# A change to a kernel

A Trainium2 kernel in raw Bass. Each change is traced through the code before it is run; then its result is given, and at the end why.

## The inputs

From the reference program:

~~~python
D_MODEL = 1024
BATCH = 1
SEQ = 1024
DEPTH = 2
DEC_BATCH = 8
DEC_SEQ = 8
PAST_LEN = 8192
PAGE_SIZE = 128
N_MIXERS = 2
N_POOL_LAYERS = (DEPTH + 1) // 2
N_GLA_LAYERS = DEPTH // 2
EXPAND = 2
D_INNER = EXPAND * D_MODEL
POOL_WINDOWS = (2, 4, 8, 16)
N_POOL_GROUPS = len(POOL_WINDOWS)
POOL_GROUP = D_INNER // N_POOL_GROUPS
POOL_BUF = max(POOL_WINDOWS) - 1
GLA_HEADS = 4
GLA_DK = D_MODEL // 2
GLA_DV = D_INNER
GLA_HK = GLA_DK // GLA_HEADS
GLA_HV = GLA_DV // GLA_HEADS
GLA_RANK = 16
GLA_GATE_NORM = 16.0
GLA_CHUNK = 32
GLA_IN = 2 * GLA_DK + 2 * GLA_DV + GLA_RANK
EPS = 1e-6
F32 = jnp.float32
kernel_name = 'hybrid_pool_gla_adaln_step'
_drawn_inputs = setup_inputs
def setup_inputs(seed: int = 0) -> dict:
    key = jax.random.key(seed)
    ks = jax.random.split(key, 20)
    nrm = lambda k, s, sc: jax.random.normal(k, s, F32) * sc
    return {
        'x_prompt': nrm(ks[0], (BATCH, SEQ, D_MODEL), 1.0),
        'x_sample': nrm(ks[1], (DEC_BATCH, DEC_SEQ, D_MODEL), 1.0),
        'c_prompt': nrm(ks[2], (BATCH, D_MODEL), 1.0),
        'c_sample': nrm(ks[3], (DEC_BATCH, D_MODEL), 1.0),
        'state_pool': nrm(ks[4], (N_POOL_LAYERS, DEC_BATCH, POOL_BUF, D_INNER), 1.0),
        'state_gla': nrm(ks[5], (N_GLA_LAYERS, DEC_BATCH, GLA_HEADS, GLA_HK, GLA_HV), 1.0),
        'ada_w': nrm(ks[6], (DEPTH, D_MODEL, 3 * D_MODEL), 0.5 * D_MODEL ** -0.5),
        'ada_b': nrm(ks[7], (DEPTH, 3 * D_MODEL), 0.02),
        'norm_g': 1.0 + nrm(ks[8], (DEPTH, D_MODEL), 0.02),
        'pool_w_in': nrm(ks[9], (N_POOL_LAYERS, D_MODEL, 2 * D_INNER), D_MODEL ** -0.5),
        'pool_w_grp': nrm(ks[10], (N_POOL_LAYERS, N_POOL_GROUPS, POOL_GROUP, POOL_GROUP), POOL_GROUP ** -0.5),
        'pool_scale': 1.0 + nrm(ks[11], (N_POOL_LAYERS, D_INNER), 0.02),
        'pool_w_out': nrm(ks[12], (N_POOL_LAYERS, D_INNER, D_MODEL), D_INNER ** -0.5),
        'gla_w_in': nrm(ks[13], (N_GLA_LAYERS, D_MODEL, GLA_IN), D_MODEL ** -0.5),
        'gla_w_gate_up': nrm(ks[14], (N_GLA_LAYERS, GLA_RANK, GLA_DK), GLA_RANK ** -0.5),
        'gla_b_gate': nrm(ks[15], (N_GLA_LAYERS, GLA_DK), 0.1),
        'gla_norm_g': 1.0 + nrm(ks[16], (N_GLA_LAYERS, GLA_DV), 0.02),
        'gla_w_out': nrm(ks[17], (N_GLA_LAYERS, GLA_DV, D_MODEL), GLA_DV ** -0.5),
        'final_g': 1.0 + nrm(ks[18], (D_MODEL,), 0.02),
    }
def setup_inputs(seed=0):
    import zlib
    import numpy as np
    out = dict(_drawn_inputs(seed))
    spreads = {}
    factors = {'pool_scale': 8.0, 'gla_norm_g': 8.0, 'final_g': 2.896}
    for name, (base, spread) in spreads.items():
        noise = np.random.default_rng([zlib.crc32(name.encode()), seed]).standard_normal(out[name].shape)
        drawn = base * np.exp(spread * noise) if base else spread * noise
        out[name] = __import__('jax').numpy.asarray(drawn.astype(out[name].dtype))
    for name, factor in factors.items():
        out[name] = (out[name] * factor).astype(out[name].dtype)
    return out
~~~

## The kernel

This version passes the check below. Parts that the changes do not touch are left out, as marked.

~~~python
import concourse.bass as bass
from concourse import mybir
from contextlib import ExitStack
P = 128
D = 1024
DI = 2048
KD = D // P
NG = 4
GW = DI // NG
KG = GW // P
TP = 1024
NB = 8
TS = 8
NS = NB * TS
T = TP + NS
BUF = 15
SEG = BUF + TS
WE = BUF + TP + NB * SEG
SE0 = BUF + TP
RANK = 16
CH = 32
SUP = 4 * CH
# ... lines 23 to 28 stand in the diff
NVEC = 108
POOL_PLAN = [("U0", 1, "0"), ("U1", 1, "1"), ("U2", 1, "0"), ("U3", 1, "1"), ("Z0", 1, "0"),
             ("G01", 1, "10"), ("G23", 1, "10"), ("Z1", 1, "1"), ("Z2", 1, "0"), ("Z3", 1, "1"),
             ("O01", 1, "01"), ("O23", 1, "01"), ("O45", 1, "01"), ("O67", 1, "01")]
GLA_PLAN = [("Q", 1, "0"), ("K", 1, "1"), ("LG", 0, "0"), ("V0", 1, "1"), ("V1", 1, "0"), ("VT0", 0, "1"),
            ("V2", 1, "0"), ("VT1", 0, "1"), ("V3", 1, "0"), ("VT2", 0, "1"), ("VT3", 0, "1"),
            ("Z0", 1, "0"), ("Z1", 1, "0"), ("Z2", 1, "0"), ("ATT", 0, "1"), ("Z3", 1, "0"), ("NRM", 0, "1"),
            ("O01", 1, "01"), ("O23", 1, "01"), ("O45", 1, "01"), ("O67", 1, "01")]
FILL_START, FILL_STEP = 7, 2
MINIS = 11
class Plan:
    def __init__(self, rows):
        self.unit, self.slot, self.names, self.after = {}, {}, [], []
        self.set, self.place, self.in_set = [], [], [0, 0]
        for name, slots, sets in rows:
            self.unit[name] = len(self.set)
            for c in sets:
                self.set.append(int(c))
                self.place.append(self.in_set[int(c)])
                self.in_set[int(c)] += 1
            if slots:
                self.slot[name] = len(self.names)
                self.names.append(name)
                self.after.append(len(self.set))
        self.units, self.slots = len(self.set), len(self.names)
def trunk(nc, x_prompt, x_sample, c_prompt, c_sample, state_pool, state_gla, ada_w, ada_b, norm_g,
          pool_w_in, pool_w_grp, pool_scale, pool_w_out, gla_w_in, gla_w_gate_up, gla_b_gate,
          gla_norm_g, gla_w_out, final_g, y_prompt, y_sample, new_pool_prompt, new_gla_prompt,
          new_pool_sample, new_gla_sample):
    f32, f32r, i8 = mybir.dt.float32, mybir.dt.float32r, mybir.dt.int8
    ACT, ALU = mybir.ActivationFunctionType, mybir.AluOpType
    ds = bass.ds
    PP, GP = Plan(POOL_PLAN), Plan(GLA_PLAN)
    ctx = ExitStack()
    with ctx:
        def sb(name, shape, dt=f32, stack=ctx):
            return stack.enter_context(nc.sbuf_tensor(name, shape, dt))
        ident = sb("ident", [P, P])
        ones = sb("ones", [P, P])
        causal = sb("causal", [P, P], i8)
        causal_s = sb("causal_s", [P, NS], i8)
# ... lines 70 to 76 stand in the diff
        gs_tmp = sb("gs_tmp", [P, NS])
        xT = sb("xT", [P, KD, T])
        oT = sb("oT", [P, KG, T])
        stage = sb("stage", [P, 2, 1024])
        w_hi = sb("w_hi", [P, 2, 1024], f32r)
        w_lo = sb("w_lo", [P, 2, 1024], f32r)
        G = sb("G", [P, WE + 1])
        PQ = sb("PQ", [P, 2 * (T + NS) + 364])
        SZ = sb("SZ", [P, T])
        early = ExitStack()
        ada_stage = sb("ada_stage", [P, KD, P], stack=early)
# ... lines 88 to 97 stand in the diff
        w_gl_hi = sb("w_gl_hi", [P, KD, RANK], f32r, stack=low_rank)
        w_gl_lo = sb("w_gl_lo", [P, KD, RANK], f32r, stack=low_rank)
        low_rank.close()
        S = sb("S", [P, GW])
        qd = sb("qd", [P, SUP])
        qs = sb("qs", [P, SUP])
        ks = sb("ks", [P, SUP])
        ksT = sb("ksT", [P, 2, P])
        att = sb("att", [P, 2, SUP])
        att_s = sb("att_s", [P, NS])
        att_hl = sb("att_hl", [P, 2, NS], f32r)
        ksm = sb("ksm", [P, 2, P], f32r)
# ... lines 110 to 115 stand in the diff
        start.close()
        end = ExitStack()
        y_rows = sb("y_rows", [P, NSUP + 1, D], stack=end)
        g_rows = sb("g_rows", [P, D], stack=end)
        squares = sb("squares", [P, D], stack=end)
        y_sum = sb("y_sum", [P, NSUP + 1], stack=end)
        y_rms = sb("y_rms", [P, NSUP + 1], stack=end)
        end.close()
        h_hi = sb("h_hi", [P, KD, T], f32r)
        h_lo = sb("h_lo", [P, KD, T], f32r)
        heads = ExitStack()
        qT = sb("qT", [P, T], stack=heads)
        kT = sb("kT", [P, T], stack=heads)
        L = sb("L", [P, T], stack=heads)
        Kp = sb("Kp", [P, 4, SUP], stack=heads)
        qd_s = sb("qd_s", [P, NS], stack=heads)
        ki_s = sb("ki_s", [P, NS], stack=heads)
        ks_s = sb("ks_s", [P, NS], stack=heads)
        ksT_s = sb("ksT_s", [P, P], stack=heads)
        v = sb("v", [P, NSUP, GW], stack=heads)
        v_s = sb("v_s", [P, GW], f32r, stack=heads)
        heads.close()
        start = ExitStack()
        ada0_gate = sb("ada0_gate", [P, 2, KD, 512], stack=start)
        start.close()
        between = ExitStack()
        sq_all = sb("sq_all", [P, KD, T], stack=between)
        between.close()
        a_hi = sb("a_hi", [P, KG, T], f32r)
        a_lo = sb("a_lo", [P, KG, T], f32r)
        s1 = PQ[:, 0:WE]
        s2 = PQ[:, 1300:1300 + WE]
        vT = [PQ[:, 0:T + NS], PQ[:, T + NS:2 * (T + NS)]]
        szT = [PQ[:, 0:T], PQ[:, T:2 * T], SZ[:], PQ[:, 0:T]]
        scaled = [SZ[:], PQ[:, T:2 * T]]
        sqo = [G[:, i * GW:(i + 1) * GW] for i in range(2)]
        rms_diag = G[:, 0:T]
        rms_row = G[:, 0:T]
        sqx = [PQ[:, i * 364:(i + 1) * 364] for i in range(4)]
        ht = [PQ[:, (4 + i) * 364:(5 + i) * 364] for i in range(2)]
        hto = [PQ[:, 6 * 364:7 * 364], G[:, KD * NS:KD * NS + 364]]
        hs = G[:, 0:KD * NS].rearrange("p (k t) -> p k t", k=KD)
        xrow = [G[:, 0:D], PQ[:, 0:D], PQ[:, 1300:1300 + D], SZ[:, 0:D], stage[:, 0, :]] + \
               [oT[:, i, 0:D] for i in range(KG)]
# ... lines 160 to 166 stand in the diff
        ps = [psA, psB]
        psX = ctx.enter_context(nc.psum_tensor("psX", [P, 2, 512], f32))
        X = [psX[:, i, :] for i in range(2)]
        ps_y = [psA[:, 0:2, :], psB[:, 0:2, :], psX[:, :, :]]
        def sem(name):
            return ctx.enter_context(nc.semaphore(name))
        c_loaded, vec_loaded, consts_ready = sem("c_loaded"), sem("vec_loaded"), sem("consts_ready")
        x_loaded = [sem(f"x_loaded{i}") for i in range(NSUP + 1)]
        ada0_loaded = [sem(f"ada0_loaded{i}") for i in range(6)]
        cT_done, vT_done, cs_ready, vec_ready = sem("cT_done"), sem("vecT_done"), sem("cs_ready"), sem("vec_ready")
        xT_done, xT_ready = sem("xT_done"), sem("xT_ready")
        mod_done, mod_ready, gate_ready = sem("mod_done"), sem("mod_ready"), sem("gate_ready")
        mod_rows_done, mod_rows_out = sem("mod_rows_done"), sem("mod_rows_out")
        sq_last_ready = sem("sq_last_ready")
        sq_ready, ss_done, std_ready, rstd_ready = sem("sq_ready"), sem("ss_done"), sem("std_ready"), sem("rstd_ready")
        ht_ready, hhi_ready, h_ready, hs_ready, hshi_ready = (sem("ht_ready"), sem("hhi_ready"), sem("h_ready"),
                                                              sem("hs_ready"), sem("hshi_ready"))
        hfull_ready, h_odd_ready = sem("hfull_ready"), sem("h_odd_ready")
        x_final = sem("x_final")
# ... lines 186 to 198 left out
        ada_loaded, mini_done, mini_free = sem("ada_loaded"), sem("mini_done"), sem("mini_free")
# ... lines 200 to 231 left out
        def split_slot(lay, plan, eng, g, j):
# ... lines 233 to 235 left out
            nc.scalar.activation(w_hi[:, j % 2, :], stage[:, j % 2, :], ACT.Copy).then_inc(lay.hi_done, 1)
# ... lines 237 to 242 left out
        def root(act, r, t):
            n0, w = NT[t]
            act.wait_ge(ss_done, 24 * r + 8 * t + 8)
            nc.scalar.activation(rstd[:, n0:n0 + w], ps[1][:, t, 0:w], ACT.Sqrt, bias=eps[:, 0:1],
                                 scale=1.0 / D).then_inc(std_ready, 1)
# ... lines 248 to 264 left out
        def norm_sums(pe, r):
            i = 0
            for t, (n0, w) in enumerate(NT):
                for k in range(KD):
# ... lines 269 to 272 left out
                    src = sq_all[:, k, n0:n0 + w] if r else sqx[i % 4][:, 0:w]
                    nc.tensor.matmul(ps[1][:, t, 0:w], ones[:], src, start=(k == 0),
# ... lines 275 to 283 left out
        def h_vector(dve, r, mod, before):
# ... lines 285 to 299 left out
            for i in range(0, 24, 2):
                if i in before:
                    before[i]()
                if i == 16:
                    a_s = mod[:, 8:16, 1:NC_].unsqueeze(3).broadcast_to([P, KD, NB, TS])
                    sh_s = mod[:, 0:8, 1:NC_].unsqueeze(3).broadcast_to([P, KD, NB, TS])
                    r_s = rstd[:, TP:T].rearrange("p (b t) -> p b t", b=NB).unsqueeze(1).broadcast_to([P, KD, NB, TS])
# ... lines 307 to 328 left out
        def h_scalar(act, r, mod, before):
            for i, (t, k) in enumerate(h_order[r]):
# ... lines 331 to 334 left out
                src = (hto if k % 2 else ht)[(i // 2) % 2][:, 0:w]
                nc.scalar.activation(h_hi[:, k, n0:n0 + w], src, ACT.Identity,
                                     bias=mod[:, k, 0:1]).then_inc(hhi_ready, 1)
                if k % 2:
                    act.wait_ge(hhi_ready, 24 * r + i + 1)
                    nc.scalar.activation(src, src, ACT.Identity, bias=mod[:, k, 0:1]).then_inc(hfull_ready, 1)
            act.wait_ge(hs_ready, 3 * r + 3)
            nc.scalar.activation(h_hi[:, :, TP:T], hs, ACT.Copy).then_inc(hshi_ready, 1)
        def mod_finish(dve, r, mod, k0, k1):
            g_b = vecT[:, V_NG + 8 * r + k0:V_NG + 8 * r + k1].unsqueeze(2).broadcast_to([P, k1 - k0, NC_])
# ... lines 345 to 382 left out
        def add_branch(dve, lay, plan, g, name, mod, chain):
            for half in range(2):
                m = int(name[1]) + half
                u = plan.unit[name] + half
                src = ps[plan.set[u]]
                dve.wait_ge(lay.unit_done, units(plan, g, u + 1))
                nc.vector.tensor_tensor(gs_tmp[:].rearrange("p (b t) -> p b t", b=NB),
                                        src[:, 2, N2P:N2P + NS].rearrange("p (b t) -> p b t", b=NB),
                                        mod[:, 16 + m, 1:NC_].unsqueeze(2).broadcast_to([P, NB, TS]),
                                        ALU.mult).then_inc(chain_v, 1)
                chain[0] += 1
                for t, n0, _, w in token_parts():
                    last = nc.vector.scalar_tensor_tensor(
                        out=xT[:, m, n0:n0 + w], in0=src[:, t, 0:w], scalar=mod[:, 16 + m, 0:1],
# ... lines 397 to 402 left out
        def gate_tile(dve, lay, plan, g, i, chain):
            u = plan.unit[f"Z{i}"]
            dve.wait_ge(lay.evac[plan.set[u]], evacs(plan, g, u))
            nc.vector.tensor_tensor(oT[:, i, :], oT[:, i, :], SZ[:], ALU.mult).then_inc(chain_v, 1)
            chain[0] += 1
            dve.wait_ge(chain_v, chain[0])
            nc.vector.tensor_copy(a_hi[:, i, :], oT[:, i, :]).then_inc(chain_v, 1)
            chain[0] += 1
            dve.wait_ge(chain_v, chain[0])
            nc.vector.tensor_tensor(a_lo[:, i, :], oT[:, i, :], a_hi[:, i, :].bitcast(f32),
                                    ALU.subtract).then_inc(lay.act_ready, 1)
            dve.wait_ge(lay.act_ready, g * KG + i + 1)
        def add_head(dve, g, name, chain):
            for half in range(2):
                m = int(name[1]) + half
                u = GP.unit[name] + half
                src, row = ps[GP.set[u]], scaled[half]
                dve.wait_ge(L1.unit_done, units(GP, g, u + 1))
                nc.vector.tensor_tensor(row[:, TP:T].rearrange("p (b t) -> p b t", b=NB),
                                        src[:, 2, N2P:N2P + NS].rearrange("p (b t) -> p b t", b=NB),
                                        mods[1][:, 16 + m, 1:NC_].unsqueeze(2).broadcast_to([P, NB, TS]),
                                        ALU.mult).then_inc(chain_v, 1)
                chain[0] += 1
                for t, n0, _, w in token_parts():
                    last = nc.vector.scalar_tensor_tensor(
                        out=row[:, n0:n0 + w], in0=src[:, t, 0:w], scalar=mods[1][:, 16 + m, 0:1],
# ... lines 429 to 435 left out
        def silu_out(act, lay, plan, g, i):
# ... lines 437 to 440 left out
            for t, (n0, w) in enumerate(NT):
                last = nc.scalar.activation(SZ[:, n0:n0 + w], ps[plan.set[u]][:, t, 0:w], ACT.Silu)
# ... lines 443 to 452 left out
        def _(sp):
            sp.dma_start(c_rows[0:1, :], c_prompt).then_inc(c_loaded, 16)
            sp.dma_start(c_rows[1:NC_, :], c_sample).then_inc(c_loaded, 16)
            for lo, src in ((V_ADAB, ada_b.rearrange("l (m p) -> (l m) p", p=P)),
# ... lines 457 to 461 left out
                sp.dma_start(vec_rows[lo:lo + src.shape[0], :], src).then_inc(vec_loaded, 16)
            for s in range(NSUP + 1):
                n = P if s < NSUP else NS
                src = x_prompt[0, s * P:(s + 1) * P, :] if s < NSUP else x_sample.rearrange("b t n -> (b t) n")
                sp.dma_start(xrow[s][0:n, :], src).then_inc(x_loaded[s], 16)
# ... lines 467 to 469 left out
            sp.dma_start(new_pool_sample[0, :, 0:BUF - TS, :], state_pool[0, :, TS:BUF, :]).then_inc(copied, 16)
            with sp.Fori(0, NG) as g:
                def load(j):
# ... lines 473 to 476 left out
                    if name[0] in "UZ":
                        src = w_in0[:, :, ds(g * GW + (DI if name[0] == "Z" else 0) + i * P, P)]
                        dst = dst.rearrange("p (k n) -> p k n", k=KD)
                    else:
                        src = (w_grp if name[0] == "G" else w_out0)[:, ds(g * KG, KG), i * P:(i + 2) * P]
                        dst = dst.rearrange("p (k n) -> p k n", k=KG)
                    sp.dma_start(dst, src).then_inc(L0.w_loaded[j % 2], 16)
                def load_ada(a, minis):
                    wait_apart(sp, mini_done, g * MINIS + minis + 1)
                    sp.dma_start(ada_stage[:], ada_v[1][:, :, ds(g * 6 * P + a * P, P)]).then_inc(ada_loaded, 16)
# ... lines 487 to 505 left out
            with sp.Fori(0, NG) as g:
# ... lines 507 to 519 left out
                def load(j):
# ... lines 521 to 523 left out
                    if name[0] == "O":
                        i = int(name[1])
                        src = w_out1[:, ds(g * KG, KG), i * P:(i + 2) * P]
                        dst = dst.rearrange("p (k n) -> p k n", k=KG)
                    else:
# ... lines 529 to 531 left out
                        src = w_in1[:, :, ds(col, P)]
                        dst = dst.rearrange("p (k n) -> p k n", k=KD)
                    sp.dma_start(dst, src).then_inc(L1.w_loaded[j % 2], 16)
# ... lines 535 to 552 left out
            sp.dma_start(g_rows[:], final_g.unsqueeze(0).broadcast_to([P, D])).then_inc(g_rows_loaded, 16)
            for i in range(4):
                sp.wait_ge(s0_stored[i], 16 * (1 + 2 * NG))
            sp.wait_ge(S_stored, 16 * (1 + NG))
            for s in range(NSUP + 1):
                n = P if s < NSUP else NS
                sp.wait_ge(y_evac, s + 1)
                dst = y_prompt[0, s * P:(s + 1) * P, :] if s < NSUP else y_sample.rearrange("b t n -> (b t) n")
                sp.dma_start(dst, y_rows[0:n, s, :]).then_inc(y_stored, 16)
            sp.wait_ge(y_stored, 16 * (NSUP + 1))
            sp.wait_ge(copied, 16)
        @block.gpsimd
        def _(pool):
            n = 0
            def link(ins):
                nonlocal n
                n += 1
                ins.then_inc(chain_p, 1)
                pool.wait_ge(chain_p, n)
            link(pool.memset(ident[:], 0.0))
            link(pool.affine_select(out=ident[:], in_=ident[:], compare_op=ALU.not_equal, fill=1.0, base=0,
                                    pattern=[[-1, P]], channel_multiplier=1))
            link(pool.memset(ones[:], 1.0))
            link(pool.memset(causal[:], 1))
            link(pool.affine_select(out=causal[:], in_=causal[:], compare_op=ALU.is_ge, fill=0, base=0,
                                    pattern=[[1, P]], channel_multiplier=-1))
            link(pool.memset(seq_two[:], 1.0))
            link(pool.affine_select(out=seq_two[:], in_=seq_two[:], compare_op=ALU.is_ge, fill=0.0, base=0,
                                    pattern=[[-NS, 2], [-TS, NB]], channel_multiplier=1))
            link(pool.affine_select(out=seq_two[:], in_=seq_two[:], compare_op=ALU.is_ge, fill=0.0, base=TS - 1,
                                    pattern=[[NS, 2], [TS, NB]], channel_multiplier=-1))
            link(pool.tensor_tensor(seq_rows[:], seq_two[:, 0, :], seq_two[:, 1, :], ALU.add))
            causal_two = mod1[:].rearrange("p m c -> p (m c)")[:, 0:2 * NS].rearrange("p (h c) -> p h c", h=2)
            for h in range(2):
                cs3 = causal_two[:, h, :].rearrange("p (b t) -> p b t", b=NB)
                link(pool.memset(cs3, 1.0))
                link(pool.affine_select(out=cs3, in_=cs3, compare_op=ALU.is_ge, fill=0.0, base=-NS * h,
                                        pattern=[[-TS, NB], [0, TS]], channel_multiplier=1))
                link(pool.affine_select(out=cs3, in_=cs3, compare_op=ALU.is_ge, fill=0.0, base=NS * h,
                                        pattern=[[TS, NB], [1, TS]], channel_multiplier=-1))
            link(pool.tensor_tensor(causal_two[:, 0, :], causal_two[:, 0, :], causal_two[:, 1, :], ALU.add))
            link(pool.tensor_copy(causal_s[:], causal_two[:, 0, :]))
            link(pool.memset(win_on[:], 0.0))
            for k in range(3):
                link(pool.memset(win_on[:, k + 1:NG, k:k + 1], 1.0))
            for g in range(NG):
                w = 2 << g
                link(pool.memset(win_inv[:, g:g + 1], 1.0 / w))
                link(pool.memset(cnt_inv[:, g, :], 1.0 / w))
# ... lines 602 to 607 stand in the diff
            h_pool(pool, 0)
            with pool.Fori(0, NG) as g:
                for j in range(PP.slots):
                    lo_slots(L0, PP, pool, g, j)
            n0, w = NT[2]
            pool.wait_ge(x_final, 1)
            for k in range(KD):
                pool.tensor_tensor(sq_all[:, k, n0:n0 + w], xT[:, k, n0:n0 + w], xT[:, k, n0:n0 + w],
                                   ALU.mult).then_inc(sq_last_ready, 1)
            pool.wait_ge(wgl_hi, 1)
            pool.tensor_tensor(w_gl_lo[:], w_gl[:], w_gl_hi[:].bitcast(f32), ALU.subtract).then_inc(wgl_lo, 1)
            pool.sem_inc(L1.lo_done, 2)
            h_pool(pool, 1)
            pool.sem_clear(chain_p)
            with pool.Fori(0, NG) as g:
                for j in range(GP.slot["Z1"] + 1):
                    lo_slots(L1, GP, pool, g, j)
                wait_apart(pool, L1.unit_done, units(GP, g, GP.unit["V0"] + 1))
                pool.memset(Kp[:], 0.0).then_inc(kp_zero, 1)
                def scale_kp(s):
# ... lines 628 to 635 left out
                    pool.wait_ge(osq_ready, g * (NSUP + 1) + s + 1)
                    pool.tensor_tensor(q[:, 0:2 * n], q[:, 0:2 * n], q[:, 2 * n:4 * n], ALU.add).then_inc(chain_p, 1)
                    pool.wait_ge(chain_p, s + 1)
                    pool.tensor_tensor(q[:, 0:n], q[:, 0:n], q[:, n:2 * n], ALU.add).then_inc(osum_ready, 1)
                scale_kp(0)
                scale_kp(1)
                for s in range(NSUP + 1):
                    if s + 2 < NSUP:
                        scale_kp(s + 2)
                    if s == 1:
                        lo_slots(L1, GP, pool, g, GP.slot["Z2"])
                    if s == 5:
                        lo_slots(L1, GP, pool, g, GP.slot["Z3"])
                    if s == NSUP:
                        lo_slots(L1, GP, pool, g, GP.slot["O01"])
                    square_sum(s)
                for j in range(GP.slot["O23"], GP.slots):
                    lo_slots(L1, GP, pool, g, j)
                pool.sem_clear(chain_p)
# ... lines 655 to 661 stand in the diff
                n = P if s < NSUP else NS
                act.wait_ge(xT_done, s + 1)
                nc.scalar.activation(xT[:, :, s * P:s * P + n],
                                     ps[s % 2][:, 0:2, :].rearrange("p a (k t) -> p (a k) t", k=4)[:, :, 0:n],
                                     ACT.Copy).then_inc(xT_ready, 1)
# ... lines 667 to 673 stand in the diff
                rows_out(3)
                act.wait_ge(mod_ready, 2)
            rows_out(0)
            rows_out(1)
            act.wait_ge(mod_ready, 1)
            h_scalar(act, 0, mods[0], {12: upper_rows, 20: lambda: rows_out(4)})
            rows_out(5)
            act.sem_inc(mini_free, 1)
            act.sem_inc(hist_evac, 1)
            act.sem_inc(tail_stored[0], 32)
            act.sem_inc(tail_stored[1], 32)
            with act.Fori(0, NG) as g:
                def u_out(i):
                    u = PP.unit[f"U{i}"]
                    act.wait_ge(L0.unit_done, units(PP, g, u + 1))
                    act.wait_ge(pooled, g * KG + i + 1)
                    act.wait_ge(hist_T, g * KG + i + 3)
                    seg = G[:, SE0:SE0 + NB * SEG].rearrange("p (b r) -> p b r", b=NB)
                    nc.scalar.activation(seg[:, :, 0:BUF], X[0][:, 0:NB * BUF].rearrange("p (b r) -> p b r", b=NB),
                                         ACT.Copy).then_inc(hist_evac, 1)
                    for t, n0, _, w in token_parts():
                        nc.scalar.activation(G[:, BUF + n0:BUF + n0 + w], ps[PP.set[u]][:, t, 0:w], ACT.Copy)
                    smp = ps[PP.set[u]][:, 2, N2P:N2P + NS]
                    nc.scalar.activation(seg[:, :, BUF:SEG], smp.rearrange("p (b t) -> p b t", b=NB), ACT.Copy)
                    act.wait_ge(mini_done, g * MINIS + (1 + i) + 1)
                    nc.scalar.activation(tail[:, 0:NS], smp, ACT.Copy)
                    nc.scalar.activation(tail[:, NS:NS + BUF], ps[PP.set[u]][:, 2, N2P - BUF:N2P], ACT.Copy)\
                        .then_inc(L0.evac[PP.set[u]], 1)
                def ada_row(a, mini):
# ... lines 703 to 709 stand in the diff
                        X[1][:, 2 * P:2 * P + NC_], ACT.Identity, bias=vecT[:, ds(g * 6 + (V_ADAB + 24 + a), 1)])
                def tail_store(i):
                    act.wait_ge(mini_done, g * MINIS + (1 + i) + 2)
                    if i == 0:
                        ada_out(0)
                    act.wait_ge(tail_stored[i % 2], g * 64 + (i // 2) * 32 + 32)
                    nc.scalar.activation(tail_out[:, i % 2, :], X[1][0:NS + BUF, 0:P], ACT.Copy).then_inc(mini_free, 1)
                    act.wait_ge(mini_free, g * MINIS + (1 + i) + 2)
                    act.dma_start(new_pool_sample[0, :, BUF - TS:BUF, ds(g * GW + i * P, P)],
                                  tail_out[0:NS, i % 2, :]).then_inc(tail_stored[i % 2], 16)
                    act.dma_start(new_pool_prompt[0, 0, :, ds(g * GW + i * P, P)],
                                  tail_out[NS:NS + BUF, i % 2, :]).then_inc(tail_stored[i % 2], 16)
                split_slot(L0, PP, act, g, 0)
                split_slot(L0, PP, act, g, 1)
                def last_ada():
                    act.wait_ge(mini_done, g * MINIS + MINIS + 1)
                    ada_out(5).then_inc(mini_free, 1)
                extra = {0: lambda: ada_row(0, 0), 1: lambda: tail_store(0), 2: lambda: tail_store(1),
                         3: lambda: tail_store(2), 4: lambda: tail_store(3), 5: lambda: ada_row(1, 5),
# ... lines 729 to 744 left out
            nc.scalar.activation(w_gl_hi[:], w_gl[:], ACT.Copy).then_inc(wgl_hi, 1)
            act.wait_ge(mod_ready, 3)
            h_scalar(act, 1, mods[1], {2: lambda: root(act, 1, 1), 10: lambda: root(act, 1, 2)})
            with act.Fori(0, NG) as g:
                def copy_out(name, dst, scale=1.0, wait=None):
# ... lines 750 to 753 left out
                    for t, (n0, w) in enumerate(NT):
                        last = nc.scalar.activation(dst[:, n0:n0 + w], ps[GP.set[u]][:, t, 0:w], ACT.Copy, scale=scale)
                    if name[0] == "V":
                        last = nc.scalar.activation(dst[:, T:T + NS], ps[GP.set[u]][:, 2, N2P:N2P + NS], ACT.Copy)
# ... lines 758 to 786 left out
                nc.scalar.activation(dec[:, NSUP:NSUP + NB], L[:, TP + TS - 1:T:TS], ACT.Exp).then_inc(dec_ready, 1)
# ... lines 788 to 811 left out
                def ksT_out(s):
# ... lines 813 to 815 left out
                    nc.scalar.activation(ksT[:, s % 2, :], ps[1][:, 1, 0:P], ACT.Copy).then_inc(ksT_ready, 1)
                def o_out(s):
                    if s < NSUP:
                        act.wait_ge(o_done, g * NSUP + s + 1)
                        src, c = ps[1][:, 0, :], slice(s * SUP, (s + 1) * SUP)
                    else:
                        act.wait_ge(smp_o_done, g + 1)
                        src, c = X[1][:, 256:512], slice(TP, T)
                    if s >= 2:
                        act.wait_ge(oms_done, g * (NSUP + 1) + s - 1)
                    nc.scalar.activation(sqo[s % 2][:, 0:src.shape[1]], src, ACT.Square).then_inc(osq_ready, 1)
                    nc.scalar.activation(oT[:, :, c], src.rearrange("p (e t) -> p e t", e=KG), ACT.Copy)\
                        .then_inc(o_evac if s < NSUP else smp_o_evac, 1)
                def gate_in(i):
# ... lines 830 to 833 left out
                    for t, (n0, w) in enumerate(NT):
                        last = nc.scalar.activation(szT[i][:, n0:n0 + w], ps[GP.set[u]][:, t, 0:w], ACT.Silu)
                    last.then_inc(L1.evac[GP.set[u]], 1)
                def high(i):
                    act.wait_ge(gated, g * KG + i + 1)
                    nc.scalar.activation(a_hi[:, i, :], oT[:, i, :], ACT.Copy).then_inc(gated_hi, 1)
# ... lines 840 to 842 left out
                nc.scalar.activation(ksT_s[:], ps[1][:, 1, 0:P], ACT.Copy).then_inc(smp_ksT, 1)
# ... lines 844 to 861 left out
                nc.scalar.activation(rms_cols[:, 0:NSUP], X[1][:, 0:NSUP], ACT.Sqrt, bias=eps[:, 0:1],
                                     scale=1.0 / GW)
                nc.scalar.activation(rms_cols[0:NS, NSUP:NSUP + 1], X[1][0:NS, NSUP:NSUP + 1], ACT.Sqrt,
# ... lines 865 to 873 left out
                for t, (n0, w) in enumerate(NT):
                    last = nc.scalar.activation(rms_row[:, n0:n0 + w], ps[GP.set[u]][:, t, 0:w], ACT.Copy)
# ... lines 876 to 879 left out
            for s in range(NSUP + 1):
# ... lines 881 to 887 left out
                nc.scalar.activation(y_rms[0:n, s:s + 1], y_sum[0:n, s:s + 1], ACT.Sqrt, bias=eps[0:n, 0:1],
                                     scale=1.0 / D).then_inc(y_root, 1)
        @block.vector
        def _(dve):
            chain = [0]
            def link(ins):
                chain[0] += 1
                ins.then_inc(chain_v, 1)
                dve.wait_ge(chain_v, chain[0])
# ... lines 897 to 902 left out
            def mod_part(part, half, m):
                bias = vecT[:, V_ADAB + m:V_ADAB + m + 4].unsqueeze(2).broadcast_to([P, 4, NC_])
                c = half * 4 * NC_
                return nc.vector.tensor_tensor(mods[0][:, m:m + 4, :],
                                               ps[0][:, part, c:c + 4 * NC_].rearrange("p (m c) -> p m c", c=NC_),
# ... lines 908 to 925 left out
            with dve.Fori(0, NG) as g:
                chain[0] = 0
                def pool_tile(i):
# ... lines 929 to 931 left out
                    src, dst, have = s1, s2, 1
                    for k in range(3):
                        sh = 2 << k
                        lo = have + sh
                        link(nc.vector.scalar_tensor_tensor(
                            out=dst[:, lo:WE], in0=src[:, lo - sh:WE - sh],
                            scalar=win_on[:].rearrange("p g k -> p (g k)")[:, ds(g * 3 + k, 1)],
                            in1=src[:, lo:WE], op0=ALU.mult, op1=ALU.add))
                        src, dst, have = dst, src, lo
                    diff = s1[:, 0:T]
                    inv = win_inv[:, ds(g, 1)]
                    nc.vector.scalar_tensor_tensor(out=diff[:, 0:TP], in0=src[:, BUF:BUF + TP], scalar=inv,
                                                   in1=G[:, BUF:BUF + TP], op0=ALU.mult, op1=ALU.subtract)
                    seg = src[:, SE0:SE0 + NB * SEG].rearrange("p (b r) -> p b r", b=NB)[:, :, BUF:SEG]
# ... lines 946 to 948 left out
                    link(nc.vector.tensor_tensor(diff[:, 0:16], src[:, BUF:BUF + 16],
# ... lines 950 to 959 left out
                for m in range(KG):
                    u = PP.unit["G01"] + m
                    dve.wait_ge(L0.unit_done, units(PP, g, u + 1))
                    for t, (n0, w) in enumerate(NT):
                        last = nc.vector.tensor_scalar(oT[:, m, n0:n0 + w], ps[PP.set[u]][:, t, 0:w],
# ... lines 965 to 973 left out
            dve.wait_ge(mini_free, 1 + MINIS * NG)
# ... lines 975 to 988 left out
            with dve.Fori(0, NG) as g:
# ... lines 990 to 994 left out
                for s in range(NSUP):
                    c = slice(s * SUP, (s + 1) * SUP)
                    nc.vector.tensor_tensor_scan(L[:, c], ones[:, 0:SUP], L[:, c], 0.0, ALU.mult, ALU.add)
                for b in range(NB):
                    c = slice(TP + b * TS, TP + (b + 1) * TS)
                    last = nc.vector.tensor_tensor_scan(L[:, c], ones[:, 0:TS], L[:, c], 0.0, ALU.mult, ALU.add)
# ... lines 1001 to 1020 left out
                def scale_qk(s):
                    c = slice(s * SUP, (s + 1) * SUP)
# ... lines 1023 to 1029 left out
                def att_out(s):
# ... lines 1031 to 1033 left out
                    nc.vector.copy_predicated(att[:, s % 2, :], causal[:], X[0][:, 0:P])\
# ... lines 1035 to 1057 left out
                def gate_product(i):
                    u = GP.unit[f"Z{i}"]
                    dve.wait_ge(L1.evac[0], evacs(GP, g, u))
                    nc.vector.scalar_tensor_tensor(out=oT[:, i, :], in0=oT[:, i, :],
                                                   scalar=vecT[:, ds(g * KG + (V_GN + i), 1)], in1=szT[i],
                                                   op0=ALU.mult, op1=ALU.mult).then_inc(gated, 1)
                def low(i):
# ... lines 1065 to 1071 left out
                    nc.vector.tensor_tensor(a_lo[:, i, :], oT[:, i, :], a_hi[:, i, :].bitcast(f32),
# ... lines 1073 to 1076 left out
                l_end = L[:, TP + TS - 1:T:TS].unsqueeze(2).broadcast_to([P, NB, TS])
# ... lines 1078 to 1089 left out
                link(nc.vector.copy_predicated(att_s[:], causal_s[:], X[0][:, 0:NS]))
# ... lines 1091 to 1120 left out
                nc.vector.tensor_tensor(rms_diag[:, 0:TP].rearrange("p (s t) -> p s t", s=NSUP),
                                        ident[:].unsqueeze(1).broadcast_to([P, NSUP, P]),
                                        rms_cols[:, 0:NSUP].unsqueeze(2).broadcast_to([P, NSUP, P]), ALU.mult)
                nc.vector.tensor_scalar(rms_diag[0:NS, TP:T], ident[0:NS, 0:NS], rms_cols[0:NS, NSUP:NSUP + 1], None,
# ... lines 1125 to 1148 left out
        def _(pe):
            pe.wait_ge(consts_ready, 1)
            pe.wait_ge(c_loaded, 32)
            for k in range(KD):
                last = nc.tensor.transpose(X[0][:, k * NC_:(k + 1) * NC_], c_rows[:, k * P:(k + 1) * P],
                                           ident[0:NC_, 0:NC_])
            last.then_inc(cT_done, 1)
            pe.wait_ge(vec_loaded, 16 * 6)
            nc.tensor.transpose(X[1][:, 0:NVEC], vec_rows, ident[0:NVEC, 0:NVEC]).then_inc(vT_done, 1)
            pe.wait_ge(vT_done, 1)
            pe.sem_inc(mini_done, 1)
            pe.sem_inc(hist_T, 2)
            for s in range(NSUP + 1):
                n = P if s < NSUP else NS
                pe.wait_ge(x_loaded[s], 16)
                if s >= 2:
                    pe.wait_ge(xT_ready, s - 1)
                for k in range(KD):
                    last = nc.tensor.transpose(ps[s % 2][:, k // 4, (k % 4) * P:(k % 4) * P + n],
                                               xrow[s][0:n, k * P:(k + 1) * P], ident[0:n, 0:n])
                last.then_inc(xT_done, 1)
            pe.wait_ge(cs_ready, 1)
            pe.wait_ge(vec_ready, 1)
            pe.wait_ge(xT_ready, NSUP + 1)
            norm_sums(pe, 0)
            def mod_turn(i):
# ... lines 1175 to 1183 stand in the diff
                if i >= 2:
# ... lines 1185 to 1192 stand in the diff
                    mod_turn(i).then_inc(mod_done, 1)
            h_wait(pe, 0)
            pe.wait_ge(gate_ready, 1)
            pe.sem_inc(L0.unit_done, 3)
            def start_sets(lay):
                pe.sem_inc(lay.evac[0], 1)
                pe.sem_inc(lay.evac[1], 1)
            start_sets(L0)
            with pe.Fori(0, NG) as g:
                def hist_mini(i):
                    pe.wait_ge(hist_evac, g * KG + i + 1)
                    pe.wait_ge(hist_loaded[i % 2], g * 32 + (i // 2) * 16 + 16)
# ... lines 1205 to 1219 stand in the diff
                    wait_apart(pe, L0.evac[PP.set[u]], evacs(PP, g, u))
                    wait_apart(pe, mini_free, g * MINIS + (1 + i) + 1)
                    if i == 0:
                        ada_turn()
                    nc.tensor.transpose(X[1][0:NS + BUF, 0:P], tail[:], ident[:]).then_inc(mini_done, 1)
                for name in PP.names:
                    if name[0] == "U":
                        hist_mini(int(name[1]))
                    if name[0] in "UZ":
                        project(pe, L0, PP, g, name)
                    elif name[0] == "G":
                        project_inner(pe, L0, PP, g, name, diff_ready)
                    else:
                        project_inner(pe, L0, PP, g, name, L0.act_ready)
                    j = PP.slot[name]
                    if j == 0:
                        ada_mini(0, 0)
                    if 1 <= j <= 4:
                        tail_mini(j - 1)
                    if 5 <= j <= 9:
                        ada_mini(j - 4, j)
                    if j == 10:
                        wait_apart(pe, mini_free, g * MINIS + MINIS)
# ... lines 1243 to 1256 left out
            with pe.Fori(0, NG) as g:
                def v_transpose(i):
                    u = GP.unit[f"VT{i}"]
                    src = GP.unit[f"V{i}"]
                    set_ready(pe, L1, GP, g, u)
                    pe.wait_ge(L1.evac[GP.set[src]], evacs(GP, g, src))
                    for s in range(NSUP + 1):
                        last = nc.tensor.transpose(ps[GP.set[u]][:, s // 4, (s % 4) * P:(s % 4 + 1) * P],
                                                   vT[i % 2][:, s * P:(s + 1) * P], ident[:])
# ... lines 1266 to 1276 left out
                def fill(n):
# ... lines 1278 to 1287 left out
                def scores(s):
# ... lines 1289 to 1294 left out
                    for b in range(4):
                        last = nc.tensor.matmul(X[0][:, b * CH:(b + 1) * CH], Kp[:, b, :], qd[:, b * CH:(b + 1) * CH],
                                                start=True, stop=True)
                    last.then_inc(att_done, 1)
                def key_rows(s):
# ... lines 1300 to 1304 left out
                    nc.tensor.transpose(ps[1][:, 1, 0:P], ks[:], ident[:]).then_inc(kT_done, 1)
# ... lines 1306 to 1327 left out
                def sample_scores():
                    set_ready(pe, L1, GP, g, GP.unit["ATT"])
                    pe.wait_ge(smp_ready, g + 1)
                    for half in (slice(0, NS), slice(NS, P)):
                        last = nc.tensor.matmul(X[0][half, 0:NS], ki_s[:], qd_s[:], start=True, stop=True)
                    last.then_inc(smp_att, 1)
                    for half in (slice(0, NS), slice(NS, P)):
                        last = nc.tensor.matmul(ps[1][half, 1, 0:P], ks_s[:], ident[:], start=True, stop=True)
                    last.then_inc(smp_kT, 1)
                def sample_intra():
                    pe.wait_ge(smp_attr, g + 1)
                    for e in range(KG):
                        for part in range(2):
                            nc.tensor.matmul(X[1][:, 256 + e * NS:256 + (e + 1) * NS], v_s[:, e * P:(e + 1) * P],
                                             att_hl[:, part, :], start=(e == 0 and part == 0), stop=False,
                                             skip_group_check=True)
                def sample(b):
                    pe.wait_ge(s0_loaded[b % 4], g * 32 + (b // 4) * 16 + 16)
                    for e in range(KG):
                        c = 256 + e * NS + b * TS
                        last = nc.tensor.matmul(X[1][:, c:c + TS], v[:, b, e * P:(e + 1) * P],
                                                qd_s[:, b * TS:(b + 1) * TS], start=False,
# ... lines 1350 to 1360 left out
                def mean_square(s):
                    pe.wait_ge(osum_ready, g * (NSUP + 1) + s + 1)
                    nc.tensor.matmul(X[1][:, s:s + 1], sqo[s % 2][:, 0:P], ones[:, 0:1], start=False,
# ... lines 1364 to 1374 left out
                fill(3)
                v_transpose(3)
                fill(1)
                sample_scores()
                fill(1)
# ... lines 1380 to 1382 left out
                fill(FILL_START - 5)
                for s in range(NSUP + 2):
                    if s <= NSUP:
                        fill(1)
# ... lines 1387 to 1389 left out
                    if s < NSUP:
                        output(s)
                        update(s)
                        fill(FILL_STEP - 1)
# ... lines 1394 to 1417 left out
            for s in range(NSUP + 1):
# ... lines 1419 to 1421 left out
                for k in range(KD):
                    last = nc.tensor.transpose(ps_y[s % 3][0:n, k // 4, (k % 4) * P:(k % 4 + 1) * P],
                                               xT[:, k, s * P:s * P + n], ident[:])
# ... lines 1425 to 1428 left out
_OUTS = [("y_prompt", (1, TP, D)), ("y_sample", (NB, TS, D)), ("new_pool_prompt", (1, 1, BUF, DI)),
# ... lines 1430 to 1447 left out
~~~

## The check

Each version is built for the chip and then run in the instruction-level simulator with its race detector on. The run must end, and the outputs must be finite and agree with the reference within bounds. A version can fail by a data race, a semaphore race, a deadlock, NaN or inf, wrong values, a read of memory that it has not written, or a refusal by the build. The simulator fills memory that was never written with NaN and refuses most reads of bytes that still belong to an earlier tile.

## Change 1, to the kernel above

~~~diff
--- before.py
+++ after.py
@@ -23,6 +23,7 @@
 NSUP = TP // SUP
 EPS = 1e-6
 NC_ = 1 + NB
+CG = 32
 NT = [(0, 364), (364, 362), (726, 362)]
 N2P = TP - NT[2][0]
 V_ADAB, V_NG, V_PS, V_BG, V_GN, V_FG = 0, 48, 64, 80, 84, 100
@@ -70,7 +71,6 @@
         seq_two = sb("seq_two", [P, 2, NB])
         seq_rows = sb("seq_rows", [P, NB])
         vecT = sb("vecT", [P, NVEC])
-        csT = sb("csT", [P, KD, NC_])
         mod1 = sb("mod1", [P, 24, NC_])
         cnt_inv = sb("cnt_inv", [P, NG, 16])
         eps = sb("eps", [P, 1])
@@ -88,10 +88,12 @@
         hist = sb("hist", [NB * BUF, 2, P], stack=early)
         tail_out = sb("tail_out", [NS + BUF, 2, P], stack=early)
         tail = sb("tail", [P, NS + BUF], stack=early)
-        mod_row = sb("mod_row", [NC_, P], stack=early)
+        mod_row = sb("mod_row", [P, P], stack=early)
         mods = [sb("mod0", [P, 24, NC_], stack=early), mod1]
         win_on = sb("win_on", [P, NG, 3], stack=early)
         win_inv = sb("win_inv", [P, NG], stack=early)
+        csT = sb("csT", [P, KD * NC_ + CG - NC_], stack=early)
+        sel = sb("sel", [P, NC_], stack=early)
         early.close()
         low_rank = ExitStack()
         w_gl = sb("w_gl", [P, KD, RANK], stack=low_rank)
@@ -110,6 +112,7 @@
         dec = sb("dec", [P, NSUP + NB])
         rms_cols = sb("rms_cols", [P, NSUP + 1])
         w_up = sb("w_up", [P, P])
+        sb("line_pad", [P, 8])
         start = ExitStack()
         ada0_parts = sb("ada0", [P, 4, KG * T], stack=start)
         ada0 = [ada0_parts[:, i, 0:KD * 512].rearrange("p (k n) -> p k n", k=KD) for i in (0, 2, 1, 3)]
@@ -160,7 +163,7 @@
         rstd = SZ
         vec_rows = ada_stage[0:NVEC, 0, :]
         c_rows = stage[0:NC_, 1, :]
-        mod_rows = oT[0:NC_].rearrange("p k t -> p (k t)")[:, 0:3 * D]
+        mod_rows = oT[:].rearrange("p k t -> p (k t)")[:, 0:3 * D]
         glT = PQ[:, 2 * (T + NS):2 * (T + NS) + NT[0][1]]
         psA = ctx.enter_context(nc.psum_tensor("psA", [P, 3, 512], f32))
         psB = ctx.enter_context(nc.psum_tensor("psB", [P, 3, 512], f32))
@@ -602,6 +605,11 @@
                 for t in range(w - 1):
                     link(pool.memset(cnt_inv[:, g, t:t + 1], 1.0 / (t + 1)))
             link(pool.memset(eps[:], EPS))
+            link(pool.memset(csT[:], 0.0))
+            link(pool.memset(sel[:], 0.0))
+            for j in range(4):
+                link(pool.affine_select(out=sel[:], in_=sel[:], compare_op=ALU.not_equal, fill=1.0, base=-CG * j,
+                                        pattern=[[-1, NC_]], channel_multiplier=1))
             pool.memset(gs_tmp[:], 0.0).then_inc(consts_ready, 1)
             pool.wait_ge(xT_done, NSUP + 1)
             pool.sem_inc(L0.lo_done, 2)
@@ -655,7 +663,7 @@
         @block.scalar
         def _(act):
             act.wait_ge(cT_done, 1)
-            nc.scalar.activation(csT[:].rearrange("p k c -> p (k c)"), X[0][:, 0:KD * NC_], ACT.Silu).then_inc(cs_ready, 1)
+            nc.scalar.activation(csT[:, 0:KD * NC_], X[0][:, 0:KD * NC_], ACT.Silu).then_inc(cs_ready, 1)
             act.wait_ge(vT_done, 1)
             nc.scalar.activation(vecT[:], X[1][:, 0:NVEC], ACT.Copy).then_inc(vec_ready, 1)
             for s in range(NSUP + 1):
@@ -667,7 +675,7 @@
             squares_first(act)
             def rows_out(i):
                 act.wait_ge(mod_rows_done, i + 1)
-                nc.scalar.activation(mod_rows[:, i * 512:(i + 1) * 512], X[i % 2][0:NC_, :], ACT.Copy)\
+                nc.scalar.activation(mod_rows[:, i * 512:(i + 1) * 512], X[i % 2], ACT.Copy)\
                     .then_inc(mod_rows_out, 1)
             def upper_rows():
                 rows_out(2)
@@ -703,7 +711,7 @@
                     act.wait_ge(mini_done, g * MINIS + mini + 2)
                     if mini >= 6:
                         ada_out(a - 1)
-                    nc.scalar.activation(mod_row[:], X[1][0:NC_, P:2 * P], ACT.Copy).then_inc(mini_free, 1)
+                    nc.scalar.activation(mod_row[:], X[1][:, P:2 * P], ACT.Copy).then_inc(mini_free, 1)
                 def ada_out(a):
                     return nc.scalar.activation(
                         mods[1][:].rearrange("p m c -> p (m c)")[:, ds(g * 6 * NC_ + a * NC_, NC_)],
@@ -1175,9 +1183,9 @@
                 pe.wait_ge(mod_rows_out, i + 1)
                 for m in range(4):
                     c = (4 * (i % 2) + m) * NC_
-                    last = nc.tensor.transpose(ps[0][:, i // 2, c:c + NC_],
-                                               mod_rows[:, i * 512 + m * P:i * 512 + (m + 1) * P],
-                                               ident[0:NC_, 0:NC_])
+                    last = nc.tensor.matmul(ps[0][:, i // 2, c:c + NC_],
+                                            mod_rows[:, i * 512 + m * P:i * 512 + (m + 1) * P], sel[:],
+                                            start=True, stop=True)
                 return last
             for i in range(6):
                 pe.wait_ge(ada0_loaded[i], 16)
@@ -1185,8 +1193,9 @@
                     pe.wait_ge(mod_rows_out, i - 1)
                 src = ada0[i] if i < 4 else ada0_gate[:, i - 4]
                 for k in range(KD):
-                    last = nc.tensor.matmul(X[i % 2][0:NC_, :], csT[:, k, :], src[:, k, :], start=(k == 0),
-                                            stop=(k == KD - 1))
+                    rows = slice(CG * (k % 4), CG * (k % 4) + CG)
+                    last = nc.tensor.matmul(X[i % 2][rows, :], csT[:, k * NC_:k * NC_ + CG], src[:, k, :], start=(k < 4),
+                                            stop=(k >= 4))
                 last.then_inc(mod_rows_done, 1)
                 if i % 2:
                     mod_turn(i - 1)
@@ -1205,15 +1214,16 @@
                     nc.tensor.transpose(X[0][:, 0:NB * BUF], hist[:, i % 2, :], ident[0:NB * BUF, 0:NB * BUF])\
                         .then_inc(hist_T, 1)
                 def ada_turn():
-                    return nc.tensor.transpose(X[1][:, 2 * P:2 * P + NC_], mod_row[:], ident[0:NC_, 0:NC_])
+                    return nc.tensor.matmul(X[1][:, 2 * P:2 * P + NC_], mod_row[:], sel[:], start=True, stop=True)
                 def ada_mini(a, mini):
                     wait_apart(pe, mini_free, g * MINIS + mini + 1)
                     if mini >= 6:
                         ada_turn()
                     pe.wait_ge(ada_loaded, g * 96 + a * 16 + 16)
                     for k in range(KD):
-                        last = nc.tensor.matmul(X[1][0:NC_, P:2 * P], csT[:, k, :], ada_stage[:, k, :], start=(k == 0),
-                                                stop=(k == KD - 1))
+                        rows = slice(CG * (k % 4), CG * (k % 4) + CG)
+                        last = nc.tensor.matmul(X[1][rows, P:2 * P], csT[:, k * NC_:k * NC_ + CG], ada_stage[:, k, :], start=(k < 4),
+                                                stop=(k >= 4))
                     last.then_inc(mini_done, 1)
                 def tail_mini(i):
                     u = PP.unit[f"U{i}"]
~~~

### Trace

**1. The hunks.**
- `CG = 32`, a constant.
- `csT` leaves the main stack, where it was [P, 8, 9] (288 bytes).
- `mod_row` grows to [P, P]. `csT` [P, 95] and `sel` [P, 9] join the `early` stack.
- `line_pad` [P, 8] follows `w_up`.
- `mod_rows` covers 128 partitions of `oT`.
- gpsimd adds memsets of `csT` and `sel`, and four `affine_select`s on `sel`.
- ACT: the Silu target is `csT[:, 0:72]`. `rows_out` and `ada_row` copy 128 partitions of X.
- PE: `mod_turn` and `ada_turn` become matmuls against `sel`. The `ada0` matmuls and `ada_mini` write quadrant `k % 4` with 32 weight columns.

**2. Indices of the quadrant matmuls.** `csT[:, k * NC_:k * NC_ + CG]`: k=0 reads 0:32, k=3 reads 27:59, k=7 reads 63:95. The width is 72+32-9 = 95, so this stays in bounds. The output rows are 0:32, 32:64, 64:96 and 96:128, all legal column tile starts. Rows 0..8 of quadrant q get the contributions of k=q and k=q+4. Rows 9..31 hold products of neighbouring columns or of the zero pad, and are finite.

**3. Flags.** `start=(k < 4)` opens each quadrant once, and k=4..7 accumulate. Could the start of k=1 clear the bits of k=0? The Trainium skill's PSUM page measures the zero region as bank × quadrants written, so quadrant 1's start leaves quadrant 0 alone. The groups are independent. In `ada_mini`, X[1] columns 128:256 share a bank with the `ada_turn` output at 256:265 and the tail transpose at 0:128. Those are complete single writes, so losing their bits costs nothing.

**4. `sel`.** The expression is p - c - 32j, and 1.0 is filled where it is zero. For j=0..3, sel[32j+c, c] = 1. The product sums rows c, 32+c, 64+c and 96+c, which is the full sum over k. Junk rows meet 0. The arithmetic is right.

**5. Order of the fills.** The `csT` memset is linked before `consts_ready`. PE waits `consts_ready`, then transposes and raises `cT_done`, and ACT writes Silu after `cT_done`. Under their own names, columns 72:95 are zero and 0:72 are written before PE's `cs_ready` wait. That closes, provided nothing else holds those bytes.

**6. `mod_rows` over `oT`.** `xrow[5..8]` also lie in `oT`, across all partitions. `rows_out(0)` waits `mod_rows_done` ≥ 1, which PE raises after its transposes of `xrow`. 3072 columns fit in 4352. This closes.

**7. Where do `csT` and `sel` lie?** `early` is closed before `low_rank` and `S`, so the tensors from `S` on reuse its bytes. `ada0_parts`, and later `h_hi`, start right after `line_pad`. `early` must therefore not be longer than the run `S`..`line_pad`. The printed lists are complete, so add up the bytes per partition.

`early`:
- `ada_stage` 4096
- `hist` 1024, total 5120
- `tail_out` 1024, total 6144
- `tail` 79*4 = 316, total 6460
- `mod_row` 512, total 6972
- `mod0` 864, total 7836
- `win_on` 48, total 7884
- `win_inv` 16, total 7900
- `csT` 380, total 8280
- `sel` 36, total 8316

The reused run:
- `S` 2048
- `qd`, `qs`, `ks` 1536, total 3584
- `ksT` 1024, total 4608
- `att` 1024, total 5632
- `att_s` 256, total 5888
- `att_hl` 512, total 6400
- `ksm` 1024, total 7424
- `dec` 64, total 7488
- `rms_cols` 36, total 7524
- `w_up` 512, total 8036
- `line_pad` 32, total 8068

Before the change the figures were 7900 against 8036, so `early` ended inside the run. Now it is 8316 against 8068, and the last 248 bytes of `early` lie over the first 248 bytes of `ada0_parts` and `h_hi`.

**8. Would padding rescue it?** With each tensor rounded to 32 bytes, `early` is 4096+1024+1024+320+512+864+64+32+384+64 = 8384 and the run is 8096. With 64 bytes, it is 8448 against 8128. The overlap stays either way. `low_rank` takes only 1536 bytes at the bottom and is freed before `S`.

**9. Which bytes.** Unpadded, `csT` starts at 7900, so the boundary 8068 is its column 42. Columns 42..94 lie on floats 0..52 of `ada0_parts[:, 0, :]`, and `sel` on floats 53..61. `ada0[0]` is part 0, viewed as k × 512, so these are weights of k=0 for i=0. `h_hi` also starts there, so they are `h_hi[:, 0, 0:62]` as well.

**10. First meeting.** The DMA of `ada0[0]` must land before PE's `pe.wait_ge(ada0_loaded[0], 16)`. Its issue line is left out, so any wait before it is not visible. The memsets of `csT` and `sel` and ACT's Silu write the same bytes. Printed waits order those writes only with PE and ACT. PE then reads both tensors from these bytes: `csT[:, 63:95]` and `src[:, 0, 0:53]` overlap. Whichever write comes last, one operand is corrupt.

**11. Meeting that rests on printed lines.** ACT does `rows_out(0)`, `rows_out(1)`, waits `mod_ready` 1, then enters `h_scalar(act, 0, ...)`, which writes `h_hi[:, 0, 0:364]` at its first tile (t=0, k=0). `upper_rows` comes only at index 12. PE meanwhile goes on to i=2 and i=3. These read `csT` for k=2 (18:50), k=3 and up to k=7, and every `mod_turn` reads `sel[:]`. For i=2, PE waits `mod_rows_out` ≥ 1 and `ada0_loaded[2]`, neither of which concerns `h_hi`. ACT's write waits on the mods of half 0 only. Nothing orders the ACT write of `h_hi[:, 0, 0:62]` with PE's reads of `csT` columns 42 and up for i=2 and i=3. In the passing layout this was safe because i=2 and 3 use parts 1 and 3.

**12. Later.** In the L0 loop `ada_mini` reads `csT[:, 63:95]` and `ada_turn` reads `sel`, both now holding h values. The layer-1 modulation would be wrong even if no race were reported.

**13. Other places.** The ACT copies read all 128 partitions of X, which all four quadrants have written. `c_rows` and `vec_rows` are unchanged. The total SBUF use shrinks by 256 bytes, so no space refusal is expected.

**14. Weighing.** The quadrant arithmetic holds. The fault is placement: `early` outgrows the bytes beneath `ada0_parts` and `h_hi`. Unordered accesses (DMA against memset or Silu, then ACT's `h_hi` write against PE's `csT` reads) are met first. Wrong values would follow behind them. The forecast is a data race.

Verdict before the run: it fails with a data race (chance of passing: 7 in 100).

### Result

The version read memory that it had not written, or went out of bounds.

~~~text
RuntimeError: Attempt to read data for sbuf tensor csT (id: 33) accessed memory that's potentially conflicting with
  - ada0 (line 66, 
~~~

## Trying a fix

Step 7 found the fault: the message, cut after `line 66`, pairs `csT` with `ada0`, the overlap of 8316 bytes against 8068. Repair needs a run at least that long; padding restores the removed 288 bytes, and merging `sel` into `csT` saves rounding.

~~~diff
--- before.py
+++ after.py
@@ -93,6 +93,6 @@
         win_on = sb("win_on", [P, NG, 3], stack=early)
         win_inv = sb("win_inv", [P, NG], stack=early)
-        csT = sb("csT", [P, KD * NC_ + CG - NC_], stack=early)
-        sel = sb("sel", [P, NC_], stack=early)
+        csT = sb("csT", [P, KD * NC_ + CG], stack=early)
+        sel = csT[:, KD * NC_ + CG - NC_:KD * NC_ + CG]
         early.close()
         low_rank = ExitStack()
@@ -113,5 +113,5 @@
         rms_cols = sb("rms_cols", [P, NSUP + 1])
         w_up = sb("w_up", [P, P])
-        sb("line_pad", [P, 8])
+        sb("line_pad", [P, 72])
         start = ExitStack()
         ada0_parts = sb("ada0", [P, 4, KG * T], stack=start)
~~~

`early` ends at 8316 bytes and the run at 8324; with 32-byte rounding both end at 8352. `h_hi` returns to its passing address, so the space total does not grow. `csT` now lies partly over `w_up`, as `mod0` already did, whose last reads follow the last reads of `csT`. The remaining risk is that the group check rejects four open quadrants in one bank, which the first failure could have hidden. Chance of passing: 77 in 100.

The patched version passed the check.

The run confirms the placement repair, which cures the fault and adds no order; no run tested `line_pad` and the merging of `sel` apart, and the patched version was not run on a chip. It gives up the 256 bytes per partition that change 1 had saved. A longer run was not the only possible repair: with `csT` on the main stack, `early` would end at 7936 bytes, inside the run. The group check accepted the four quadrants. That the last reads of `mod0` follow those of `csT` rests partly on left-out lines, and the load of `w_up`, which must come after both, is not printed.

## Why change 1 failed

Two tensors that are in use at the same time may not hold the same bytes, and semaphores do not make up for a shared address. The check's text gives the rule that most such reads are refused; the sizes in the code decide the case. Before the change, `csT` stood on the main stack and `early` ended inside the run. A chip would be harmed (not run): weights or conditioning values would be corrupt.

The trace in hindsight. Steps 7 to 10 reached the placement fault. Step 14 went wrong: "Unordered accesses ... are met first." It assumed that the race detector speaks before the ownership check. The check's text says the simulator "refuses most reads of bytes that still belong to an earlier tile", and step 10 had already found that PE reads both tensors through the same bytes. Step 10 also admits that the waits before the `ada0` load are not visible.

Step 11 claims to rest on printed lines, but it took the first tile of `h_scalar` as k=0, though `h_order` is not printed, and said that nothing orders the write, though some lines of `h_scalar` and `h_vector` are left out. The patched version ends `csT` and `sel` before `h_hi`, so the race suspected there is gone.

To carry over. When a change lengthens a closed stack whose bytes are reused, or shortens the run that reuses them, add up both sides up to the next tensor that is live at the same time. If live tensors overlap, expect the simulator's refusal of the read even where semaphores might order the accesses.
